# A change to a kernel

A Trainium2 kernel in raw Bass for eight cores. Each change is traced through the code before it is run; then its result is given, and at the end why.

## The inputs

From the reference program:

~~~python
D_MODEL = 1024
BATCH = 8
SEQ = 2048
DEPTH = 2
PLE_DIM = 256
EPS = 1e-6
MIX_W = D_MODEL
GLA_W = MIX_W // 2
DIL_W = MIX_W - GLA_W
GLA_HEADS = 4
GLA_DV = GLA_W // GLA_HEADS
GLA_DK = GLA_DV // 2
GLA_QK = GLA_HEADS * GLA_DK
GLA_LOWRANK = 16
GLA_TAU = 16.0
GLA_CHUNK = 16
DIL_HD = 64
DIL_HEADS = DIL_W // DIL_HD
DIL_PATTERNS = ((128, 1), (512, 4), (2048, 16))
BAND = 128
BLK = 128
REL_BUCKETS = 32
REL_MAX_DIST = 2048
D_FF = 4 * D_MODEL
NEG = -1e30
IN_SIZES = (GLA_QK, GLA_QK, GLA_W, GLA_W, GLA_LOWRANK, DIL_W, DIL_W, DIL_W)
IN_W = sum(IN_SIZES)
IN_SPLITS = tuple(int(c) for c in np.cumsum(IN_SIZES)[:-1])
def setup_inputs(seed: int = 0) -> dict:
    key = jax.random.key(seed)
    ks = jax.random.split(key, 20)
    nrm = lambda k, shape, s: jax.random.normal(k, shape, jnp.float32) * s
    gain = lambda k, shape: 1.0 + 0.05 * jax.random.normal(k, shape, jnp.float32)
    return {
        "x": nrm(ks[0], (BATCH, SEQ, D_MODEL), 1.0),
        "p": nrm(ks[1], (DEPTH, BATCH, SEQ, PLE_DIM), 1.0),
        "w_in": nrm(ks[2], (DEPTH, D_MODEL, IN_W), D_MODEL ** -0.5),
        "w_gla_a2": nrm(ks[3], (DEPTH, GLA_LOWRANK, GLA_QK), GLA_LOWRANK ** -0.5),
        "b_gla_a": nrm(ks[4], (DEPTH, GLA_QK), 0.1),
        "gla_norm_g": gain(ks[5], (DEPTH, GLA_DV)),
        "w_out": nrm(ks[6], (DEPTH, MIX_W, D_MODEL), MIX_W ** -0.5),
        "rel_bias": nrm(ks[7], (REL_BUCKETS, DIL_HEADS), 0.1),
        "pre_mix_g": gain(ks[8], (DEPTH, D_MODEL)),
        "post_mix_g": gain(ks[9], (DEPTH, D_MODEL)),
        "pre_mlp_g": gain(ks[10], (DEPTH, D_MODEL)),
        "post_mlp_g": gain(ks[11], (DEPTH, D_MODEL)),
        "w_mlp_in": nrm(ks[12], (DEPTH, D_MODEL, D_FF), D_MODEL ** -0.5),
        "w_mlp_out": nrm(ks[13], (DEPTH, D_FF, D_MODEL), D_FF ** -0.5),
        "w_ple_gate": nrm(ks[14], (DEPTH, D_MODEL, D_MODEL), D_MODEL ** -0.5),
        "w_ple_proj": nrm(ks[15], (DEPTH, PLE_DIM, D_MODEL), PLE_DIM ** -0.5),
    }
~~~

## The kernel

This version passes the check below. Parts that the changes do not touch are left out, as marked.

~~~python
import numpy as np
import concourse.bass as bass
import concourse.mybir as mybir
from concourse.bass_utils import run_bass_kernel_spmd
F32 = mybir.dt.float32
BF16 = mybir.dt.bfloat16
ALU = mybir.AluOpType
AF = mybir.ActivationFunctionType
SEQ = 2048
D = 1024
DEPTH = 2
IN_W = 3088
EPS = 1e-6
VROW = 768
LOADS_A = (("gv", 16), ("dq", 16), ("out", 16)) + tuple(("mlp%d" % i, 16) for i in range(16)) + (("gate", 16),)
LOADS_B = (("dk", 16), ("out", 16)) + tuple(("mlp%d" % i, 16) for i in range(16)) + (("gate", 16),)
def _load_value(loads, layer, name):
    total = sum(n for _, n in loads)
    upto = 0
    for nm, n in loads:
        upto += n
        if nm == name:
            return layer * total + upto
    raise KeyError(name)
def val_a(layer, name):
    return _load_value(LOADS_A, layer, name)
def val_b(layer, name):
    return _load_value(LOADS_B, layer, name)
NVD = 6
RES16 = [4 * (rho % 4) + rho // 4 for rho in range(16)]
def _att_doubles():
    stages = [(hh, m, 4) for hh in range(2) for m in range(4)]
    for hh in range(2):
        for c in range(4):
            if c > 0:
                kinds = [0, 1, 3, 2]
            elif hh == 0:
                kinds = [0, 1, 3]
            else:
                kinds = [1, 0, 3]
            stages += [(hh, c, kind) for kind in kinds]
    return [(stages[2 * j], stages[2 * j + 1]) for j in range(len(stages) // 2)]
DOUBLES = _att_doubles()
NDB = len(DOUBLES)
N16 = 4
def _unit_first(hh, c, kind):
    return kind != 4 and kind == (0 if (c > 0 or hh == 0) else 1)
def _unit_ends(hh, c, kind):
    return kind == (2 if c > 0 else 3)
UNIT_END = [j for hh in range(2) for c in range(4) for j, d in enumerate(DOUBLES)
            if any(s[0] == hh and s[1] == c and _unit_ends(*s) for s in d)]
PROJ_AT = [1, 3, 5, 7, 9, 11, 13, 15]
def _t5_bucket_np(dist):
    dist = np.asarray(dist, np.int64)
    d = np.maximum(dist, 1).astype(np.float32)
    large = 16 + (np.log(d / np.float32(16)) / np.float32(np.log(128.0)) * np.float32(16)).astype(np.int32)
    large = np.minimum(large, 31)
    return np.where(dist < 16, dist, large).astype(np.int64)
def _bias_tables():
# ... lines 60 to 63 left out
    i4 = np.array([4 * a + b for b in range(4) for a in range(32)])
    for (dil, prev, order) in [(1, True, i1), (1, False, i1), (4, True, i4), (4, False, i4), (16, False, np.arange(128))]:
        if prev:
            j = q + 128 - k
# ... lines 68 to 74 left out
def build(n_layers=DEPTH):
    nc = bass.Bass("TRN2", target_bir_lowering=False)
    def din(name, shape):
        return nc.dram_tensor(name, shape, F32, kind="ExternalInput").ap()
# ... lines 79 to 93 left out
    bias_d = din("bias_tab", [128, 5 * 8 * 128])
    ident_d = din("ident", [128, 128])
    caus_d = din("caus", [128, 128])
    out_d = nc.dram_tensor("out", [SEQ, D], F32, kind="ExternalOutput").ap()
    hs_d = nc.dram_tensor("h_between", [SEQ, D], F32).ap()
    vs_d = nc.dram_tensor("v_natural", [SEQ, VROW], BF16).ap()
    sb = nc.alloc_sbuf_tensor
    h = sb("h", [128, 16, D], F32)
    h_base = nc.sbuf_base - 16 * D * 4
    ident = sb("ident_sb", [128, 128], BF16)
    caus = sb("caus_sb", [128, 128], F32)
    onesf = sb("onesf", [128, 128], F32)
    gcols = sb("gcols", [128, DEPTH, 2, 8], F32)
    negb = sb("negb", [128, DEPTH, 2], F32)
    gng = sb("gng", [128, DEPTH], F32)
    ss = sb("ss", [128, 16], F32)
    sq = sb("sq", [128, 16], F32)
    rstd = sb("rstd", [128, 16], F32)
    epsc = sb("epsc", [128, 2], F32)
    junk = sb("junk", [128, D], BF16)
    xs = [sb("xs%d" % j, [128, D], BF16) for j in range(2)]
    tmp4 = sb("tmp4", [128, D], F32)
    tmp4_base = nc.sbuf_base - D * 4
    gbc = sb("gbc", [128, 1, D], F32)
    wbV = nc.alloc_sbuf_tensor_at("wbV", [128, 8, 512], BF16, offset=tmp4_base)
    Vn = nc.alloc_sbuf_tensor_at("Vn", [128, 2, 3, 16, 192], BF16, offset=h_base)
    biasM = nc.alloc_sbuf_tensor_at("biasM", [128, 5, 8, 128], BF16, offset=h_base + 36864)
    e16 = nc.alloc_sbuf_tensor_at("e16", [128, 2, SEQ], BF16, offset=h_base + 36864 + 10240)
    wbA = sb("wbA", [128, 8, 512], BF16)
    wbB = sb("wbB", [128, 8, 512], BF16)
    wbs = (wbA, wbB)
    ARENA = 112 * 1024
    arena = sb("arena", [128, ARENA], mybir.dt.uint8)
    base = nc.sbuf_base - ARENA
    base = base - base % 32
    cur = [base]
    def at(name, shape, dt):
        size = (4 if dt == F32 else 2)
        for n in shape[1:]:
            size *= n
        t = nc.alloc_sbuf_tensor_at(name, shape, dt, offset=cur[0])
        cur[0] += (size + 31) // 32 * 32
        assert cur[0] <= base + ARENA, (name, cur[0] - base)
        return t
    xnT = at("xnT", [128, 8, SEQ], BF16)
    mixT = at("mixT", [128, 8, SEQ], BF16)
    inner = cur[0]
    glrT = at("glrT", [128, SEQ], BF16)
    wa2 = at("wa2", [128, 256], BF16)
    qgz = at("qgz", [128, 2, SEQ], BF16)
# ... lines 144 to 172 left out
    PP = [nc.alloc_psum_tensor("pp%d" % i, [128, 1024], F32) for i in range(4)]
    def bank(i):
        return PP[i // 2][:, (i % 2) * 512:(i % 2) * 512 + 512]
    def bank_bf(i):
        return bank(i).bitcast(BF16).rearrange("p (a b) -> p a b", b=128)
    def S(name):
        return nc.alloc_semaphore(name)
    d_ident, d_caus, d_small, d_wa2, d_gbc, d_out = S("d_ident"), S("d_caus"), S("d_small"), S("d_wa2"), S("d_gbc"), S("d_out")
    d_x = [S("d_x%d" % g) for g in range(4)]
    d_wA, d_wB, d_wB0, d_wB1 = S("d_wA"), S("d_wB"), S("d_wB0"), S("d_wB1")
    d_wV, d_bias, d_vst, d_hs, d_pbf, d_wpp = S("d_wV"), S("d_bias"), S("d_vst"), S("d_hs"), S("d_pbf"), S("d_wpp")
    d_v = [S("d_v0"), S("d_v1")]
    d_h = [S("d_h%d" % t) for t in range(16)]
    p_tr, p_glr, p_gx, p_gq, p_gk, p_gv, p_kgT = S("p_tr"), S("p_glr"), S("p_gx"), S("p_gq"), S("p_gk"), S("p_gv"), S("p_kgT")
    p_att, p_kv, p_o, p_ssq, p_gg = S("p_att"), S("p_kv"), S("p_o"), S("p_ssq"), S("p_gg")
    p_v, p_dqk, p_qk, p_pv, p_unit, p_out = S("p_v"), S("p_dqk"), S("p_qk"), S("p_pv"), S("p_unit"), S("p_out")
    p_m1, p_m2, p_ptr, p_gate, p_proj = S("p_m1"), S("p_m2"), S("p_ptr"), S("p_gate"), S("p_proj")
    a_nss, a_nsq, a_xs, a_glr, a_e1, a_ln = S("a_nss"), S("a_nsq"), S("a_xs"), S("a_glr"), S("a_e1"), S("a_ln")
    a_Eq, a_t1, a_cc, a_alast, a_kg, a_gv, a_Sb = S("a_Eq"), S("a_t1"), S("a_cc"), S("a_alast"), S("a_kg"), S("a_gv"), S("a_Sb")
    a_osb, a_osq, a_oln, a_oex, a_silu = S("a_osb"), S("a_osq"), S("a_oln"), S("a_oex"), S("a_silu")
    a_exp, a_rln, a_rex = S("a_exp"), S("a_rln"), S("a_rex")
    a_ess, a_esq, a_hsq, a_fb, a_pT, a_hT, a_sg = S("a_ess"), S("a_esq"), S("a_hsq"), S("a_fb"), S("a_pT"), S("a_hT"), S("a_sg")
    v_init, v_nrc, v_xT, v_zero, v_scan, v_sub, v_qg = S("v_init"), S("v_nrc"), S("v_xT"), S("v_zero"), S("v_scan"), S("v_sub"), S("v_qg")
    v_kd, v_kgT, v_S0, v_Sf, v_att, v_orn, v_gmix = S("v_kd"), S("v_kgT"), S("v_S0"), S("v_Sf"), S("v_att"), S("v_orn"), S("v_gmix")
    v_one, v_vst, v_dq, v_dk, v_amix = S("v_one"), S("v_vst"), S("v_dq"), S("v_dk"), S("v_amix")
    v_erc, v_est, v_h, v_hid, v_hc, v_sgm, v_ple = S("v_erc"), S("v_est"), S("v_h"), S("v_hid"), S("v_hc"), S("v_sgm"), S("v_ple")
    def n_tr(l, u):
        return l * 48 + u + 1
    def query1(par, hh, nb):
        v = qT[64 * hh:64 * hh + 64, par, (nb // 4) * 512:(nb // 4) * 512 + 512].rearrange("p (r a) -> p r a", a=32)
        return v[:, :, 8 * (nb % 4):8 * (nb % 4) + 8]
    def query4(par, hh, c, r):
        return qT[64 * hh:64 * hh + 64, par, c * 512 + r * 128:c * 512 + (r + 1) * 128]
    def query16(par, hh, rho):
        v = qT[64 * hh:64 * hh + 64, par, :].rearrange("p (c q) -> p c q", c=4)
        return v[:, :, 32 * rho:32 * rho + 32]
    def mm_acc(ps, lhs_list, rhs_list):
        n = len(lhs_list)
        for i in range(n):
            ins = nc.tensor.matmul(ps, lhsT=lhs_list[i], rhs=rhs_list[i], start=(i == 0), stop=(i == n - 1))
        return ins
    def pe():
        nc.tensor.wait_ge(d_ident, 16)
        nc.tensor.wait_ge(v_init, 3)
        def front(l):
            def values(t):
                if t == 0:
                    nc.tensor.wait_ge(d_wV, 16 * (l + 1))
                    if l > 0:
                        nc.tensor.wait_ge(a_sg, l * 32)
                nc.tensor.wait_ge(v_xT, l * 32 + t + 1)
                if l * 16 + t >= 4:
                    nc.tensor.wait_ge(v_vst, l * 16 + t - 3)
                mm_acc(bank(t % 4), [xnT[:, dc, t * 128:(t + 1) * 128] for dc in range(8)],
                       [wbV[:, dc, :] for dc in range(8)]).then_inc(p_v, 1)
# ... lines 228 to 232 left out
        def transposes(l, u0, nt):
            for i in range(nt):
# ... lines 235 to 249 left out
                for dc in range(8):
                    ins = nc.tensor.transpose(out=pt[:, dc, :], in_=xs[j][:, dc * 128:(dc + 1) * 128], identity=ident[:, :])
                ins.then_inc(p_tr, 1)
        def gla(l):
            nc.tensor.wait_ge(v_zero, 2 * l + 2)
# ... lines 255 to 264 left out
            for pr in range(2):
                g = l * 2 + pr
                tile_gv = [0]
                def gv_tile():
                    t = tile_gv[0]
                    tile_gv[0] += 1
                    k = g * 16 + t
                    if t > 0:
                        nc.tensor.wait_ge(a_gv, k)
                    elif pr == 1:
                        nc.tensor.wait_ge(v_Sf, g * 16)
                    mm_acc(bank(7)[:, 0:256], [xnT[:, dc, t * 128:(t + 1) * 128] for dc in range(8)],
                           [wbA[:, dc, pr * 256:(pr + 1) * 256] for dc in range(8)]).then_inc(p_gv, 1)
                nc.tensor.wait_ge(d_wB0, 32 * (g + 1))
                for half in range(2):
                    tgs = (2 * half, 2 * half + 1)
                    for tg in tgs:
                        s_ = tg % 2
# ... lines 283 to 288 left out
                        nc.tensor.matmul(bank(s_), lhsT=wa2[:, pr * 128:(pr + 1) * 128], rhs=glrT[:, tg * 512:(tg + 1) * 512],
                                         start=True, stop=True).then_inc(p_gx, 1)
                    gv_tile()
                    for tg in tgs:
# ... lines 293 to 311 left out
                    for tg in tgs:
# ... lines 313 to 320 left out
                        for ch in range(4):
                            ins = nc.tensor.transpose(out=pt[:, ch, :], in_=kgT[:, s_, ch * 128:(ch + 1) * 128],
                                                      identity=ident[:, :])
                        ins.then_inc(p_kgT, 1)
                    for _ in range(2):
                        gv_tile()
                def chunk_a(n):
                    a2 = n % 2
                    csl = slice(n * 128, (n + 1) * 128)
                    nc.tensor.wait_ge(v_kd, g * 4 + n // 4 + 1)
                    nc.tensor.wait_ge(v_qg, 2 * (g * 4 + n // 4 + 1))
# ... lines 332 to 335 left out
                    for hh in range(2):
                        ins = nc.tensor.matmul(bank(2 + a2)[:, hh * 128:(hh + 1) * 128], lhsT=kdT[:, csl], rhs=qgz[:, hh, csl],
                                               start=True, stop=True, skip_group_check=True)
                    ins.then_inc(p_att, 1)
                    nc.tensor.wait_ge(a_kg, g * 4 + 4)
                    nc.tensor.wait_ge(a_gv, g * 16 + 16)
                    if n >= 2:
                        nc.tensor.wait_ge(v_Sf, g * 16 + n - 1)
                    nc.tensor.matmul(bank(6 + a2)[:, 0:256], lhsT=kg[:, n, :], rhs=gv[:, n, :], start=True,
                                     stop=True).then_inc(p_kv, 1)
                def chunk_b(n):
                    a2 = n % 2
                    csl = slice(n * 128, (n + 1) * 128)
                    nc.tensor.wait_ge(v_att, g * 16 + n + 1)
                    if n == 0:
# ... lines 351 to 356 left out
                    for hh in range(2):
                        ob = bank(4 + hh)[:, (n % 4) * 128:(n % 4 + 1) * 128]
                        nc.tensor.matmul(ob, lhsT=gv[:, n, hh * 128:(hh + 1) * 128], rhs=attm[:, a2, hh, :],
                                         start=True, stop=False, skip_group_check=True)
                        nc.tensor.matmul(ob, lhsT=Sb[:, n % 3, hh * 128:(hh + 1) * 128], rhs=qgz[:, hh, csl],
                                         start=False, stop=True, skip_group_check=True).then_inc(p_o, 1)
                def epi_ssq(tg):
                    for hh in range(2):
                        k = g * 8 + tg * 2 + hh
                        nc.tensor.wait_ge(a_osq, k + 1)
                        if tg == 0:
                            nc.tensor.wait_ge(a_e1, g * 4 + 4)
                        else:
                            nc.tensor.wait_ge(a_silu, k - 1)
                        nc.tensor.matmul(bank(hh), lhsT=onesf[:, :], rhs=scr[:, hh, 1, :], start=True,
                                         stop=True).then_inc(p_ssq, 1)
                def epi_gg(tg):
                    nc.tensor.wait_ge(d_wB1, 16 * (5 * l + 1 + 2 * (pr + 1)))
                    for hh in range(2):
                        k = g * 8 + tg * 2 + hh
                        nc.tensor.wait_ge(a_oln, k + 1)
                        mm_acc(bank(hh), [wbB[:, dc, (2 + hh) * 128:(3 + hh) * 128] for dc in range(8)],
                               [xnT[:, dc, tg * 512:(tg + 1) * 512] for dc in range(8)]).then_inc(p_gg, 1)
# ... lines 380 to 390 left out
                epi_gg(3)
        def dilated(l):
            nc.tensor.wait_ge(a_silu, (l * 2 + 2) * 8)
            nc.tensor.wait_ge(a_osb, (l * 2 + 2) * 8)
            nc.tensor.wait_ge(v_Sf, (l * 2 + 2) * 16)
            nc.tensor.wait_ge(d_wA, val_a(l, "dq"))
            nc.tensor.wait_ge(d_wB, val_b(l, "dk"))
            def project(pr, j):
                n = (l * 4 + pr) * 8 + j
                tsl = slice((j // 2) * 512, (j // 2 + 1) * 512)
                if n >= 2 and j % 2 == 0:
                    nc.tensor.wait_ge(v_dq, n // 2)
                elif n >= 2:
                    nc.tensor.wait_ge(v_dk, 3 * (n // 2))
                mm_acc(bank(6 + j % 2), [wbs[j % 2][:, dc, pr * 128:(pr + 1) * 128] for dc in range(8)],
                       [xnT[:, dc, tsl] for dc in range(8)]).then_inc(p_dqk, 1)
            def logits(pr, j):
                b = l * 4 + pr
                par = b % 2
                g = b * NDB + j
                if g >= 2:
                    nc.tensor.wait_ge(a_exp, g - 1)
                if j == 0:
                    nc.tensor.wait_ge(v_dq, (b + 1) * 4)
                    nc.tensor.wait_ge(v_dk, (b + 1) * 12)
                for half in range(2):
                    hh, c, kind = DOUBLES[j][half]
                    lb = bank(2 * (g % 2) + half)
                    lo = 128 if (kind == 0 and c == 0) else 0
                    head = 2 * pr + hh
                    nc.tensor.matmul(lb[:, lo:512], lhsT=ident[:, :],
                                     rhs=biasM[:, kind, head, :].unsqueeze(1).to_broadcast([128, (512 - lo) // 128, 128]),
                                     start=True, stop=False, skip_group_check=True)
                    for i in range(lo // 128, 4):
                        if kind == 4:
                            kt, kb, qs = kT16, RES16[4 * c + i], query16(par, hh, 4 * c + i)
                        elif kind < 2:
                            kt, kb, qs = kT1, 4 * c + i - 1 + kind, query1(par, hh, 4 * c + i)
                        else:
                            kt, kb, qs = kT4, 4 * (c - 3 + kind) + i, query4(par, hh, c, i)
                        ks = kt[64 * hh:64 * hh + 64, par, kb * 128:(kb + 1) * 128]
                        ins = nc.tensor.matmul(lb[:, i * 128:(i + 1) * 128], lhsT=ks, rhs=qs, start=False, stop=(i == 3),
                                               skip_group_check=True)
                ins.then_inc(p_qk, 1)
            def weighted(pr, j):
                b = l * 4 + pr
                n = b * (NDB - N16) + j - N16
                if j == N16:
                    nc.tensor.wait_ge(d_v[pr % 2], NVD * 16 * (l * 2 + pr // 2 + 1))
                nc.tensor.wait_ge(a_exp, b * NDB + j + 1)
                for half in range(2):
                    hh, c, kind = DOUBLES[j][half]
                    k = b * 8 + hh * 4 + c
                    ob = bank(4 + k % 2)
                    first = _unit_first(hh, c, kind)
                    if first and k >= 2:
                        nc.tensor.wait_ge(v_amix, k - 1)
                    for i in range(1 if (kind == 0 and c == 0) else 0, 4):
                        if kind < 2:
                            vt = Vn[:, pr % 2, 0, 4 * c + i - 1 + kind, 64 * hh:64 * hh + 128]
                            oc = ob.rearrange("p (r a) -> p r a", a=32)[:, :, 8 * i:8 * i + 8]
                        else:
                            vt = Vn[:, pr % 2, 1, 4 * (c - 3 + kind) + i, 64 * hh:64 * hh + 128]
                            oc = ob[:, i * 128:(i + 1) * 128]
                        ins = nc.tensor.matmul(oc, lhsT=vt, rhs=ebf[:, n % 3, half * 512 + i * 128:half * 512 + (i + 1) * 128],
                                               start=first, stop=False, skip_group_check=True)
                        first = False
                    if half == 1:
                        ins.then_inc(p_pv, 1)
                    if _unit_ends(hh, c, kind):
                        for rho in range(16):
                            ins = nc.tensor.matmul(ob[:, 32 * rho:32 * rho + 32], lhsT=Vn[:, pr % 2, 2, RES16[rho], 64 * hh:64 * hh + 128],
                                                   rhs=e16[:, hh, rho * 128 + 32 * c:rho * 128 + 32 * c + 32],
                                                   start=False, stop=(rho == 15), skip_group_check=True)
                        ins.then_inc(p_unit, 1)
            for j in range(8):
                project(0, j)
            nc.tensor.wait_ge(d_bias, 16 * (l + 1))
            for pr in range(4):
                for j in range(NDB):
                    logits(pr, j)
                    if j > N16:
                        weighted(pr, j - 1)
                    elif j == 0 and pr > 0:
                        weighted(pr - 1, NDB - 1)
                    if pr < 3 and j in PROJ_AT:
                        project(pr + 1, PROJ_AT.index(j))
            weighted(3, NDB - 1)
        def out_proj(l):
            nc.tensor.wait_ge(d_wA, val_a(l, "out"))
            nc.tensor.wait_ge(d_wB, val_b(l, "out"))
            nc.tensor.wait_ge(v_amix, (l * 4 + 4) * 8)
            nc.tensor.wait_ge(v_gmix, (l * 2 + 2) * 8)
            for t in range(16):
                pp = PP[t % 2]
                if t >= 2:
                    nc.tensor.wait_ge(v_est, l * 32 + t - 1)
                for nb_ in range(2):
                    for kc in range(8):
                        ins = nc.tensor.matmul(pp[:, nb_ * 512:(nb_ + 1) * 512], lhsT=mixT[:, kc, t * 128:(t + 1) * 128],
                                               rhs=wbs[nb_][:, kc, :], start=(kc == 0), stop=(kc == 7))
                ins.then_inc(p_out, 1)
        def mlp(l):
            def up(hf):
# ... lines 495 to 512 left out
            def down(hf):
                nc.tensor.wait_ge(v_hid, (l * 2 + hf + 1) * 64)
                for cb in range(8):
# ... lines 516 to 522 left out
                    for g4 in range(2):
# ... lines 524 to 527 left out
                        for tt in range(4):
                            t = g4 * 4 + tt
                            ins = mm_acc(bank(b)[:, tt * 128:(tt + 1) * 128], [hidT[:, fc, t * 128:(t + 1) * 128] for fc in range(32)],
                                         [wv[:, fc, :] for fc in range(32)])
                        ins.then_inc(p_m2, 1)
            transposes(l, 16, 8)
            up(0)
# ... lines 535 to 538 left out
        def ple(l):
# ... lines 540 to 542 left out
            for t in range(16):
# ... lines 544 to 546 left out
                for kc in range(2):
                    ins = nc.tensor.transpose(out=pt[:, kc, :], in_=pbf[:, t, kc * 128:(kc + 1) * 128], identity=ident[:, :])
                ins.then_inc(p_ptr, 1)
            for hf in range(2):
                transposes(l, 32 + 8 * hf, 8)
# ... lines 552 to 580 left out
    def act():
        act_ = nc.scalar.activation
        nc.scalar.wait_ge(v_init, 3)
        def norm(l, u0, t0, nt, q):
            for i in range(nt):
# ... lines 586 to 593 left out
                if l * 32 + u0 + i > 0:
                    nc.scalar.wait_ge(a_nss, l * 32 + u0 + i)
                    if l > 0 or u0 > 0:
                        nc.scalar.wait_ge(a_ess, l * 32 + (16 if u0 > 0 else 0))
                act_(out=junk[:, :], in_=h[:, t, :], func=AF.Square, accum_out=ss[:, t:t + 1]).then_inc(a_nss, 1)
            nc.scalar.wait_ge(a_nss, l * 32 + u0 + nt)
            act_(out=sq[:, t0:t0 + nt], in_=ss[:, t0:t0 + nt], func=AF.Sqrt, scale=1.0 / D, bias=epsc[:, 0:1]).then_inc(a_nsq, 1)
            nc.scalar.wait_ge(v_nrc, l * 3 + q + 1)
            for i in range(nt):
# ... lines 603 to 609 left out
        def gla(l):
# ... lines 611 to 613 left out
            for pr in range(2):
                g = l * 2 + pr
                tile_gv = [0]
                def gv_copy():
                    t = tile_gv[0]
                    tile_gv[0] += 1
                    nc.scalar.wait_ge(p_gv, g * 16 + t + 1)
                    nc.scalar.copy(out=gv[:, t, :], in_=bank(7)[:, 0:256]).then_inc(a_gv, 1)
# ... lines 622 to 624 left out
                for half in range(2):
# ... lines 626 to 634 left out
                    for tg in tgs:
                        s_ = tg % 2
                        nc.scalar.wait_ge(a_e1, g * 4 + tg + 1)
                        act_(out=scr[:, s_, 0, :], in_=scr[:, s_, 0, :], func=AF.Ln, scale=1.0, bias=epsc[:, 1:2]).then_inc(a_ln, 1)
                    gv_copy()
                    for tg in tgs:
                        s_ = tg % 2
                        nc.scalar.wait_ge(v_scan, 4 * (g * 4 + tg + 1))
                        act_(out=scr[:, s_, 2, :], in_=scr[:, s_, 1, :], func=AF.Exp, scale=-1.0 / 16.0).then_inc(a_Eq, 1)
                    gv_copy()
                    for tg in tgs:
                        s_ = tg % 2
                        nc.scalar.wait_ge(v_sub, g * 4 + tg + 1)
                        act_(out=scr[:, s_, 0, :], in_=scr[:, s_, 0, :], func=AF.Exp, scale=1.0 / 16.0).then_inc(a_t1, 1)
                    gv_copy()
                    for tg in tgs:
                        s_ = tg % 2
                        nc.scalar.wait_ge(a_Eq, g * 4 + tg + 1)
                        act_(out=scr[:, s_, 1, :], in_=scr[:, s_, 1, :], func=AF.Exp, scale=1.0 / 16.0).then_inc(a_cc, 1)
                    gv_copy()
                    for tg in tgs:
# ... lines 656 to 665 left out
                def state(n):
                    nc.scalar.wait_ge(v_Sf, g * 16 + n + 1)
                    if n >= 2:
                        nc.scalar.wait_ge(p_o, g * 32 + 2 * (n - 1))
                    elif n == 1 and pr == 1:
                        nc.scalar.wait_ge(p_o, g * 32)
                    nc.scalar.copy(out=Sb[:, (n + 1) % 3, :], in_=Sf[:, :]).then_inc(a_Sb, 1)
                def epi_copy(tg):
                    for hh in range(2):
                        k = g * 8 + tg * 2 + hh
                        nc.scalar.wait_ge(p_o, g * 32 + 8 * (tg + 1))
                        if tg == 0:
                            nc.scalar.wait_ge(v_kgT, g * 4 + 4)
                        else:
                            nc.scalar.wait_ge(v_gmix, k - 1)
                        nc.scalar.copy(out=scr[:, hh, 0, :], in_=bank(4 + hh)).then_inc(a_osb, 1)
                def epi_square(tg):
                    for hh in range(2):
                        k = g * 8 + tg * 2 + hh
                        nc.scalar.wait_ge(a_osb, k + 1)
                        act_(out=scr[:, hh, 1, :], in_=scr[:, hh, 0, :], func=AF.Square).then_inc(a_osq, 1)
                def epi_ln(tg):
                    for hh in range(2):
                        k = g * 8 + tg * 2 + hh
                        nc.scalar.wait_ge(p_ssq, k + 1)
                        act_(out=scr[:, hh, 1, :], in_=bank(hh), func=AF.Ln, scale=1.0 / 128.0, bias=epsc[:, 0:1]).then_inc(a_oln, 1)
                def epi_exp(tg):
                    for hh in range(2):
                        k = g * 8 + tg * 2 + hh
                        nc.scalar.wait_ge(a_oln, k + 1)
                        act_(out=scr[:, hh, 1, :], in_=scr[:, hh, 1, :], func=AF.Exp, scale=-0.5).then_inc(a_oex, 1)
                def epi_silu(tg):
                    for hh in range(2):
                        k = g * 8 + tg * 2 + hh
                        nc.scalar.wait_ge(p_gg, k + 1)
                        act_(out=scr[:, hh, 2, :], in_=bank(hh), func=AF.Silu).then_inc(a_silu, 1)
                state(0)
                for n in range(16):
# ... lines 704 to 706 left out
                    if tg >= 0 and n % 4 == 0:
                        epi_square(tg)
                    if tg >= 0 and n % 4 == 1:
                        epi_ln(tg)
                        epi_exp(tg)
                    if tg >= 0 and n % 4 == 3:
                        epi_silu(tg)
                    if n % 4 == 3:
                        epi_copy(n // 4)
                epi_square(3)
                epi_ln(3)
                epi_exp(3)
                epi_silu(3)
        def dilated(l):
            nc.scalar.wait_ge(v_gmix, (l * 2 + 2) * 8)
            nc.scalar.wait_ge(p_o, (l * 2 + 2) * 32)
            def exponential(pr, j):
                b = l * 4 + pr
                g = b * NDB + j
                hh, c, kind = DOUBLES[j][0]
                lo = 128 if (kind == 0 and c == 0) else 0
                nc.scalar.wait_ge(p_qk, g + 1)
                if kind == 4:
                    if b > 0:
                        nc.scalar.wait_ge(p_unit, (b - 1) * 8 + 4 * hh + 4)
                    dst = e16[:, hh, c * 512:c * 512 + 1024]
                else:
                    n = b * (NDB - N16) + j - N16
                    if n >= 3:
                        nc.scalar.wait_ge(p_pv, n - 2)
                    dst = ebf[:, n % 3, :]
                act_(out=dst[:, lo:1024], in_=PP[g % 2][:, lo:1024], func=AF.Exp).then_inc(a_exp, 1)
            def inverse(pr, unit):
                k = (l * 4 + pr) * 8 + unit
                hh = unit // 4
                up = slice(64 * hh, 64 * hh + 64)
                sp_ = slice(64 * (1 - hh), 64 * (1 - hh) + 64)
                nc.scalar.wait_ge(p_unit, k + 1)
                if k >= 2:
                    nc.scalar.wait_ge(v_amix, k - 1)
                act_(out=rs[up, k % 2, :], in_=bank(4 + k % 2)[sp_, :], func=AF.Ln).then_inc(a_rln, 1)
                nc.scalar.wait_ge(a_rln, k + 1)
                act_(out=rs[up, k % 2, :], in_=rs[up, k % 2, :], func=AF.Exp, scale=-1.0).then_inc(a_rex, 1)
            for pr in range(4):
                for j in range(NDB):
                    exponential(pr, j)
                    if j - 2 in UNIT_END:
                        inverse(pr, UNIT_END.index(j - 2))
                    if j == 1 and pr > 0:
                        inverse(pr - 1, 7)
            inverse(3, 7)
        def epilogue(src, l, i, t):
            nc.scalar.wait_ge(a_nss, l * 32 + (16 if i < 16 else 32))
            if l * 32 + i > 0:
                nc.scalar.wait_ge(a_ess, l * 32 + i)
            act_(out=junk[:, :], in_=src, func=AF.Square, accum_out=ss[:, t:t + 1]).then_inc(a_ess, 1)
            nc.scalar.wait_ge(a_ess, l * 32 + i + 1)
            act_(out=sq[:, t:t + 1], in_=ss[:, t:t + 1], func=AF.Sqrt, scale=1.0 / D, bias=epsc[:, 0:1]).then_inc(a_esq, 1)
        def out_proj(l):
            nc.scalar.wait_ge(v_nrc, l * 3 + 1)
            for t in range(16):
                nc.scalar.wait_ge(p_out, l * 16 + t + 1)
                epilogue(PP[t % 2][:, :], l, t, t)
        def mlp(l):
            def up(hf):
                for fb in range(8):
                    for q in range(8):
# ... lines 774 to 780 left out
                        if hf == 1 and q == 0 and fb > 0:
                            nc.scalar.wait_ge(v_h, l * 32 + 16 + fb)
                        act_(out=sqr[:, b % 2, :], in_=bank(b), func=AF.Square).then_inc(a_hsq, 1)
                    if hf == 1:
                        epilogue(fbuf[:, fb, :], l, 16 + fb, fb)
            def down(hf):
                for cb in range(8):
                    for g4 in range(2):
                        k = (l * 2 + hf) * 16 + cb * 2 + g4
                        nc.scalar.wait_ge(p_m2, k + 1)
                        if hf == 0 and cb == 0 and g4 == 0:
                            nc.scalar.wait_ge(p_out, l * 16 + 16)
                        if hf == 1 and cb == 0:
                            nc.scalar.wait_ge(v_h, l * 32 + 16 + (4 if g4 == 0 else 8))
                        nc.scalar.copy(out=fbuf[:, g4 * 4:(g4 + 1) * 4, cb * 128:(cb + 1) * 128],
                                       in_=bank(4 + g4).rearrange("p (t c) -> p t c", c=128)).then_inc(a_fb, 1)
# ... lines 797 to 806 left out
        def ple(l):
# ... lines 808 to 811 left out
            for hf in range(2):
# ... lines 813 to 818 left out
                for t8 in range(8):
                    t = 8 * hf + t8
                    for nb_ in range(2):
                        k = (l * 16 + t) * 2 + nb_
                        nc.scalar.wait_ge(p_gate, k + 1)
                        if t > 0:
                            nc.scalar.wait_ge(v_ple, k - 1)
                        act_(out=sgm[:, nb_, :], in_=bank((t % 2) * 2 + nb_), func=AF.Sigmoid).then_inc(a_sg, 1)
        for l in range(n_layers):
            norm(l, 0, 0, 16, 0)
# ... lines 829 to 833 left out
    def dve():
# ... lines 835 to 840 left out
        def values(l, t):
            nc.vector.wait_ge(p_v, l * 16 + t + 1)
            v.tensor_copy(out=Vst[:, t, :].rearrange("p (i o e) -> p i o e", o=3, e=64)[:, :, 0:3:2, :],
                          in_=bank(t % 4).rearrange("p (i o e) -> p i o e", o=2, e=64)).then_inc(v_vst, 1)
        def norm(l, u0, t0, nt, q, gcol):
            nc.vector.wait_ge(a_nsq, l * 3 + q + 1)
            v.reciprocal(out=rstd[:, t0:t0 + nt], in_=sq[:, t0:t0 + nt]).then_inc(v_nrc, 1)
            for i in range(nt):
                u = u0 + i
                c0 = (u if u0 == 0 else i) * 128
                dst = xnT if u0 == 0 else x2T
                if u0 == 0 and i > 0:
                    values(l, i - 1)
                nc.vector.wait_ge(p_tr, n_tr(l, u))
                v.tensor_tensor(out=dst[:, :, c0:c0 + 128], in0=bank_bf(6 + u % 2),
                                in1=gcol.unsqueeze(2).to_broadcast([128, 8, 128]), op=ALU.mult).then_inc(v_xT, 1)
        def gla(l):
            if l > 0:
# ... lines 859 to 861 left out
            for pr in range(2):
# ... lines 863 to 867 left out
                for half in range(2):
                    tgs = (2 * half, 2 * half + 1)
                    for tg in tgs:
# ... lines 871 to 874 left out
                        for ch in range(4):
                            csl = slice(ch * 128, (ch + 1) * 128)
                            v.tensor_tensor_scan(out=scr[:, s_, 1, csl], data0=onesf[:, :], data1=scr[:, s_, 0, csl], initial=0.0,
                                                 op0=ALU.mult, op1=ALU.add).then_inc(v_scan, 1)
                    for tg in tgs:
                        s_ = tg % 2
                        cc3 = scr[:, s_, 1, :].rearrange("p (a b) -> p a b", b=128)
                        nc.vector.wait_ge(v_scan, 4 * (g * 4 + tg + 1))
                        v.tensor_tensor(out=scr[:, s_, 0, :].rearrange("p (a b) -> p a b", b=128), in0=cc3,
                                        in1=cc3[:, :, 127:128].to_broadcast([128, 4, 128]), op=ALU.subtract).then_inc(v_sub, 1)
                    for tg in tgs:
                        s_ = tg % 2
# ... lines 887 to 889 left out
                        for hh in range(2):
                            ps_ = slice(hh * 64, hh * 64 + 64)
                            v.scalar_tensor_tensor(out=qgz[ps_, hh, tsl], in0=bank(2 + s_)[ps_, :], scalar=0.125,
                                                   in1=scr[ps_, s_, 2, :], op0=ALU.mult, op1=ALU.mult).then_inc(v_qg, 1)
                    for tg in tgs:
                        s_ = tg % 2
                        tsl = slice(tg * 512, (tg + 1) * 512)
                        nc.vector.wait_ge(a_cc, g * 4 + tg + 1)
                        nc.vector.wait_ge(p_gk, g * 4 + tg + 1)
                        v.tensor_tensor(out=kdT[:, tsl], in0=bank(4 + s_), in1=scr[:, s_, 1, :], op=ALU.mult).then_inc(v_kd, 1)
                    for tg in tgs:
                        s_ = tg % 2
                        nc.vector.wait_ge(a_t1, g * 4 + tg + 1)
                        if half > 0:
                            nc.vector.wait_ge(p_kgT, g * 4 + tg - 1)
                        v.tensor_tensor(out=kgT[:, s_, :], in0=bank(4 + s_), in1=scr[:, s_, 0, :], op=ALU.mult).then_inc(v_kgT, 1)
                v.memset(Sf[:, :], 0.0).then_inc(v_S0, 1)
                v.memset(Sb[:, 0, :], 0.0).then_inc(v_S0, 1)
                def chunk_a(n):
# ... lines 909 to 912 left out
                    v.tensor_tensor(out=attm[:, a2, :, :], in0=bank(2 + a2)[:, 0:256].rearrange("p (a b) -> p a b", b=128),
                                    in1=caus[:, :].unsqueeze(1).to_broadcast([128, 2, 128]), op=ALU.mult).then_inc(v_att, 1)
                    nc.vector.wait_ge(p_kv, g * 16 + n + 1)
                    nc.vector.wait_ge(a_alast, g * 4 + 4)
# ... lines 917 to 921 left out
                    v.scalar_tensor_tensor(out=Sf[:, :], in0=Sf[:, :], scalar=alast[:, n:n + 1], in1=bank(6 + a2)[:, 0:256],
                                           op0=ALU.mult, op1=ALU.add).then_inc(v_Sf, 1)
                def epi_norm(tg):
                    for hh in range(2):
                        k = g * 8 + tg * 2 + hh
                        nc.vector.wait_ge(a_oex, k + 1)
                        v.tensor_tensor(out=scr[:, hh, 0, :], in0=scr[:, hh, 0, :], in1=scr[:, hh, 1, :],
                                        op=ALU.mult).then_inc(v_orn, 1)
                def epi_mix(tg):
                    tsl = slice(tg * 512, (tg + 1) * 512)
                    nc.vector.wait_ge(d_vst, 64 * (l + 1))
                    for hh in range(2):
                        k = g * 8 + tg * 2 + hh
                        nc.vector.wait_ge(a_silu, k + 1)
                        nc.vector.wait_ge(v_orn, k + 1)
                        v.scalar_tensor_tensor(out=mixT[:, 2 * pr + hh, tsl], in0=scr[:, hh, 0, :], scalar=gng[:, l:l + 1],
                                               in1=scr[:, hh, 2, :], op0=ALU.mult, op1=ALU.mult).then_inc(v_gmix, 1)
# ... lines 939 to 951 left out
        def dilated(l):
            nc.vector.wait_ge(p_o, (l * 2 + 2) * 32)
            nc.vector.wait_ge(v_gmix, (l * 2 + 2) * 8)
            nc.vector.wait_ge(a_Sb, (l * 2 + 2) * 16)
            def project(pr, j):
                b = l * 4 + pr
                n = b * 8 + j
                tsl = slice((j // 2) * 512, (j // 2 + 1) * 512)
                nc.vector.wait_ge(p_dqk, n + 1)
                src = bank(6 + j % 2)
                if j % 2 == 0:
                    v.tensor_scalar(out=qT[:, b % 2, tsl].rearrange("p (r b a) -> p r b a", b=4, r=4),
                                    in0=src.rearrange("p (a b r) -> p r b a", b=4, r=4), scalar1=0.125, scalar2=None,
                                    op0=ALU.mult).then_inc(v_dq, 1)
                else:
                    c = j // 2
                    v.tensor_copy(out=kT16[:, b % 2, :].rearrange("p (s i) -> p s i", s=16)[:, :, 32 * c:32 * c + 32],
                                  in_=src.rearrange("p (a s) -> p s a", s=16)).then_inc(v_dk, 1)
                    v.tensor_copy(out=kT1[:, b % 2, tsl], in_=src).then_inc(v_dk, 1)
                    v.tensor_copy(out=kT4[:, b % 2, tsl].rearrange("p (r i) -> p r i", r=4),
                                  in_=src.rearrange("p (i r) -> p r i", r=4)).then_inc(v_dk, 1)
            def mix(pr, unit):
                k = (l * 4 + pr) * 8 + unit
                hh, c = unit // 4, unit % 4
                up = slice(64 * hh, 64 * hh + 64)
                nc.vector.wait_ge(a_rex, k + 1)
                v.tensor_tensor(out=mixT[up, 4 + pr, c * 512:(c + 1) * 512].rearrange("p (a b r) -> p r b a", b=4, r=4),
                                in0=bank(4 + k % 2)[up, :].rearrange("p (r b a) -> p r b a", b=4, r=4),
                                in1=rs[up, k % 2, :].rearrange("p (r b a) -> p r b a", b=4, r=4), op=ALU.mult).then_inc(v_amix, 1)
            for j in range(8):
                project(0, j)
            for pr in range(4):
                for j in range(NDB):
                    if pr < 3 and j in PROJ_AT:
                        project(pr + 1, PROJ_AT.index(j))
                    if j - 2 in UNIT_END:
                        mix(pr, UNIT_END.index(j - 2))
                    if j == 1 and pr > 0:
                        mix(pr - 1, 7)
            mix(3, 7)
        def epilogue(src, l, i, t):
            k = l * 32 + i
            nc.vector.wait_ge(a_esq, k + 1)
            v.reciprocal(out=rstd[:, t:t + 1], in_=sq[:, t:t + 1]).then_inc(v_erc, 1)
            nc.vector.wait_ge(v_erc, k + 1)
            if k > 0:
                nc.vector.wait_ge(v_h, k)
            if i < 16:
                nc.vector.wait_ge(d_h[t], 16 * (l + 1))
            v.scalar_tensor_tensor(out=tmp4[:, :], in0=src, scalar=rstd[:, t:t + 1], in1=gbc[:, 0, :], op0=ALU.mult,
                                   op1=ALU.mult).then_inc(v_est, 1)
            nc.vector.wait_ge(v_est, k + 1)
            v.tensor_tensor(out=h[:, t, :], in0=h[:, t, :], in1=tmp4[:, :], op=ALU.add).then_inc(v_h, 1)
        def out_proj(l):
            nc.vector.wait_ge(d_gbc, 16 * (2 * l + 1))
            if l > 0:
                nc.vector.wait_ge(v_hid, l * 128)
            for t in range(16):
                epilogue(PP[t % 2][:, :], l, t, t)
        def mlp(l):
            def up(hf):
# ... lines 1013 to 1034 left out
        def ple(l):
            nc.vector.wait_ge(a_xs, (l + 1) * 32)
            for hf in range(2):
# ... lines 1038 to 1043 left out
                for t8 in range(8):
                    t = 8 * hf + t8
                    for nb_ in range(2):
                        k = (l * 16 + t) * 2 + nb_
                        csl = slice(nb_ * 512, (nb_ + 1) * 512)
                        nc.vector.wait_ge(a_sg, k + 1)
                        nc.vector.wait_ge(p_proj, k + 1)
                        v.tensor_tensor(out=sgm[:, nb_, :], in0=bank(4 + t % 2), in1=sgm[:, nb_, :], op=ALU.mult).then_inc(v_sgm, 1)
                        nc.vector.wait_ge(v_sgm, k + 1)
                        v.tensor_tensor(out=h[:, t, csl], in0=h[:, t, csl], in1=sgm[:, nb_, :], op=ALU.add).then_inc(v_ple, 1)
        for l in range(n_layers):
            if l > 0:
# ... lines 1056 to 1065 left out
    def pool():
        dma = nc.gpsimd.dma_start
        def cols(w_ap, c0, n):
            return w_ap[:, c0:c0 + n].rearrange("(kc p) c -> p kc c", p=128)
        def gla_first(l):
            if l > 0:
                nc.gpsimd.wait_ge(p_gate, l * 32)
            dma(out=wbB[:, :, 256:384], in_=cols(w_in_d[l], 1536, 128)).then_inc(d_wB1, 16)
            dma(out=wbB[:, :, 0:128], in_=cols(w_in_d[l], 0, 128)).then_inc(d_wB0, 16)
            dma(out=wbB[:, :, 128:256], in_=cols(w_in_d[l], 256, 128)).then_inc(d_wB0, 16)
            dma(out=wbA[:, :, :], in_=cols(w_in_d[l], 512, 512)).then_inc(d_wA, 16)
        dma(out=ident[:, :], in_=ident_d).then_inc(d_ident, 16)
        dma(out=wbV[:, :, :], in_=cols(w_in_d[0], 2576, 512)).then_inc(d_wV, 16)
        gla_first(0)
        for l in range(n_layers):
# ... lines 1081 to 1084 left out
            if l > 0:
                nc.gpsimd.wait_ge(d_hs, 256 * l)
            dma(out=biasM[:, :, :, :], in_=bias_d.rearrange("p (k h q) -> p k h q", k=5, h=8)).then_inc(d_bias, 16)
            for pr in range(2):
                g = l * 2 + pr
# ... lines 1090 to 1193 left out
_CONST = {}
def _consts():
    if not _CONST:
        kinds = _bias_tables()
        _CONST['idx'] = np.stack([k[0] for k in kinds], 0)
        _CONST['valid'] = np.stack([k[1] for k in kinds], 0)
        _CONST['ident'] = np.eye(128, dtype=np.float32)
        kk = np.arange(128)
        _CONST['caus'] = (kk[:, None] <= kk[None, :]).astype(np.float32)
    return _CONST
# ... lines 1204 to 1228 left out
~~~

## The check

Each version is built for the chip and then run in the instruction-level simulator with its race detector on. The run must end, and the outputs must be finite and agree with the reference within bounds. A version can fail by a data race, a semaphore race, a deadlock, NaN or inf, wrong values, a read of memory that it has not written, or a refusal by the build. The simulator fills memory that was never written with NaN and refuses most reads of bytes that still belong to an earlier tile.

## Change 1, to the kernel above

~~~diff
--- before.py
+++ after.py
@@ -119,6 +119,7 @@
     Vn = nc.alloc_sbuf_tensor_at("Vn", [128, 2, 3, 16, 192], BF16, offset=h_base)
     biasM = nc.alloc_sbuf_tensor_at("biasM", [128, 5, 8, 128], BF16, offset=h_base + 36864)
     e16 = nc.alloc_sbuf_tensor_at("e16", [128, 2, SEQ], BF16, offset=h_base + 36864 + 10240)
+    lgb = nc.alloc_sbuf_tensor_at("lgb", [128, 2, 1024], F32, offset=h_base + 36864 + 10240 + 8192)
     wbA = sb("wbA", [128, 8, 512], BF16)
     wbB = sb("wbB", [128, 8, 512], BF16)
     wbs = (wbA, wbB)
@@ -194,6 +195,7 @@
     a_ess, a_esq, a_hsq, a_fb, a_pT, a_hT, a_sg = S("a_ess"), S("a_esq"), S("a_hsq"), S("a_fb"), S("a_pT"), S("a_hT"), S("a_sg")
     v_init, v_nrc, v_xT, v_zero, v_scan, v_sub, v_qg = S("v_init"), S("v_nrc"), S("v_xT"), S("v_zero"), S("v_scan"), S("v_sub"), S("v_qg")
     v_kd, v_kgT, v_S0, v_Sf, v_att, v_orn, v_gmix = S("v_kd"), S("v_kgT"), S("v_S0"), S("v_Sf"), S("v_att"), S("v_orn"), S("v_gmix")
+    v_lgb = S("v_lgb")
     v_one, v_vst, v_dq, v_dk, v_amix = S("v_one"), S("v_vst"), S("v_dq"), S("v_dk"), S("v_amix")
     v_erc, v_est, v_h, v_hid, v_hc, v_sgm, v_ple = S("v_erc"), S("v_est"), S("v_h"), S("v_hid"), S("v_hc"), S("v_sgm"), S("v_ple")
     def n_tr(l, u):
@@ -409,7 +411,7 @@
                 par = b % 2
                 g = b * NDB + j
                 if g >= 2:
-                    nc.tensor.wait_ge(a_exp, g - 1)
+                    nc.tensor.wait_ge(v_lgb, g - 1)
                 if j == 0:
                     nc.tensor.wait_ge(v_dq, (b + 1) * 4)
                     nc.tensor.wait_ge(v_dk, (b + 1) * 12)
@@ -417,10 +419,6 @@
                     hh, c, kind = DOUBLES[j][half]
                     lb = bank(2 * (g % 2) + half)
                     lo = 128 if (kind == 0 and c == 0) else 0
-                    head = 2 * pr + hh
-                    nc.tensor.matmul(lb[:, lo:512], lhsT=ident[:, :],
-                                     rhs=biasM[:, kind, head, :].unsqueeze(1).to_broadcast([128, (512 - lo) // 128, 128]),
-                                     start=True, stop=False, skip_group_check=True)
                     for i in range(lo // 128, 4):
                         if kind == 4:
                             kt, kb, qs = kT16, RES16[4 * c + i], query16(par, hh, 4 * c + i)
@@ -429,7 +427,7 @@
                         else:
                             kt, kb, qs = kT4, 4 * (c - 3 + kind) + i, query4(par, hh, c, i)
                         ks = kt[64 * hh:64 * hh + 64, par, kb * 128:(kb + 1) * 128]
-                        ins = nc.tensor.matmul(lb[:, i * 128:(i + 1) * 128], lhsT=ks, rhs=qs, start=False, stop=(i == 3),
+                        ins = nc.tensor.matmul(lb[:, i * 128:(i + 1) * 128], lhsT=ks, rhs=qs, start=True, stop=True,
                                                skip_group_check=True)
                 ins.then_inc(p_qk, 1)
             def weighted(pr, j):
@@ -465,7 +463,6 @@
                         ins.then_inc(p_unit, 1)
             for j in range(8):
                 project(0, j)
-            nc.tensor.wait_ge(d_bias, 16 * (l + 1))
             for pr in range(4):
                 for j in range(NDB):
                     logits(pr, j)
@@ -725,7 +722,7 @@
                 g = b * NDB + j
                 hh, c, kind = DOUBLES[j][0]
                 lo = 128 if (kind == 0 and c == 0) else 0
-                nc.scalar.wait_ge(p_qk, g + 1)
+                nc.scalar.wait_ge(v_lgb, g + 1)
                 if kind == 4:
                     if b > 0:
                         nc.scalar.wait_ge(p_unit, (b - 1) * 8 + 4 * hh + 4)
@@ -735,7 +732,7 @@
                     if n >= 3:
                         nc.scalar.wait_ge(p_pv, n - 2)
                     dst = ebf[:, n % 3, :]
-                act_(out=dst[:, lo:1024], in_=PP[g % 2][:, lo:1024], func=AF.Exp).then_inc(a_exp, 1)
+                act_(out=dst[:, lo:1024], in_=lgb[:, g % 2, lo:1024], func=AF.Exp).then_inc(a_exp, 1)
             def inverse(pr, unit):
                 k = (l * 4 + pr) * 8 + unit
                 hh = unit // 4
@@ -970,6 +967,26 @@
                     v.tensor_copy(out=kT1[:, b % 2, tsl], in_=src).then_inc(v_dk, 1)
                     v.tensor_copy(out=kT4[:, b % 2, tsl].rearrange("p (r i) -> p r i", r=4),
                                   in_=src.rearrange("p (i r) -> p r i", r=4)).then_inc(v_dk, 1)
+            def biased(pr, j):
+                g = (l * 4 + pr) * NDB + j
+                nc.vector.wait_ge(p_qk, g + 1)
+                if g >= 2:
+                    nc.vector.wait_ge(a_exp, g - 1)
+                if DOUBLES[j][0][2] == 4:
+                    v.tensor_tensor(out=lgb[:, g % 2, :].rearrange("p (i q) -> p i q", q=128),
+                                    in0=PP[g % 2][:, :].rearrange("p (i q) -> p i q", q=128),
+                                    in1=biasM[:, 4, 2 * pr + DOUBLES[j][0][0], :].unsqueeze(1).to_broadcast([128, 8, 128]),
+                                    op=ALU.add).then_inc(v_lgb, 1)
+                else:
+                    for half in range(2):
+                        hh, c, kind = DOUBLES[j][half]
+                        lo = 128 if (kind == 0 and c == 0) else 0
+                        csl = slice(512 * half + lo, 512 * half + 512)
+                        ins = v.tensor_tensor(out=lgb[:, g % 2, csl].rearrange("p (i q) -> p i q", q=128),
+                                              in0=PP[g % 2][:, csl].rearrange("p (i q) -> p i q", q=128),
+                                              in1=biasM[:, kind, 2 * pr + hh, :].unsqueeze(1).to_broadcast([128, (512 - lo) // 128, 128]),
+                                              op=ALU.add)
+                    ins.then_inc(v_lgb, 1)
             def mix(pr, unit):
                 k = (l * 4 + pr) * 8 + unit
                 hh, c = unit // 4, unit % 4
@@ -980,14 +997,19 @@
                                 in1=rs[up, k % 2, :].rearrange("p (r b a) -> p r b a", b=4, r=4), op=ALU.mult).then_inc(v_amix, 1)
             for j in range(8):
                 project(0, j)
+            nc.vector.wait_ge(d_bias, 16 * (l + 1))
             for pr in range(4):
                 for j in range(NDB):
-                    if pr < 3 and j in PROJ_AT:
-                        project(pr + 1, PROJ_AT.index(j))
-                    if j - 2 in UNIT_END:
-                        mix(pr, UNIT_END.index(j - 2))
-                    if j == 1 and pr > 0:
+                    biased(pr, j)
+                    if pr < 3 and j - 1 in PROJ_AT:
+                        project(pr + 1, PROJ_AT.index(j - 1))
+                    if j - 3 in UNIT_END:
+                        mix(pr, UNIT_END.index(j - 3))
+                    if j == 0 and pr > 0:
+                        mix(pr - 1, 6)
+                    if j == 2 and pr > 0:
                         mix(pr - 1, 7)
+            mix(3, 6)
             mix(3, 7)
         def epilogue(src, l, i, t):
             k = l * 32 + i
~~~

### Trace

1. Hunks, in order.
- `lgb`: F32 [128, 2, 1024] at `h_base + 36864 + 10240 + 8192`, inside `h`.
- `v_lgb`: a new semaphore.
- `logits`: the wait moves from `a_exp` to `v_lgb, g - 1`. The ident×biasM matmul goes, and each key matmul becomes `start=True, stop=True` (banks 0-3).
- PE drops its `d_bias` wait.
- `exponential` waits `v_lgb, g + 1` and reads `lgb[:, g % 2, lo:1024]`.
- DVE gains `biased`, which reads PP[0..1] and biasM and writes lgb.
- The DVE loop waits `d_bias`, then runs `biased(pr, j)`. Projections move to `j - 1`, mixes to `j - 3`, with unit 6 at the next j = 0 and unit 7 at j = 2. `mix(3, 6)` joins the tail.

2. Space. Vn takes 2·3·16·192·2 = 36864 bytes, biasM 5·8·128·2 = 10240 and e16 2·2048·2 = 8192. So lgb starts at 55296 and, with 2·1024·4 = 8192 bytes, ends at 63488. `h` holds 65536. lgb clears the three printed overlays and lies on h tiles 13 (upper half), 14 and 15 (lower half). The growth of the allocator is zero.

3. Is anything still using those h bytes when `biased` first writes? For l > 0 the gpsimd queue does `wait_ge(d_hs, 256 * l)` before the biasM load that raises `d_bias`. DVE waits `d_bias, 16 * (l + 1)` before the first `biased`, so all 16 spills of 16 have landed. The ACT norm reads of h precede the xs tiles, hence `p_tr`, which DVE waited for in its norm. The same chain covers l = 0, where h holds x. The start is ordered.

4. Is anything writing h before lgb is finished with? The epilogue waits `d_h[t], 16 * (l + 1)` for every t, so all tiles are reloaded. The reload's gate is in the left-out part. If it sits on the last `p_unit` or `v_amix`, lgb is finished: the last unit follows `weighted(3, 18)`, which waits `a_exp` for j = 18, and that exp follows `v_lgb`. Tiles 14 and 15 were not overlaid before, so an earlier gate for them would have been legal then. The printed lines do not show one, and this remains the open item.

5. The removed PE wait on `d_bias`: what else did it order? biasM is no longer read by PE. e16 is written by ACT over h, formerly behind `p_qk` and so behind `d_bias`. Now ACT waits `v_lgb, g + 1`, and DVE waited `d_bias` first. Vn keeps its own `d_v` wait.

6. The matmul flags. Each key matmul writes its own 128 columns once. The Trainium skill's PSUM page says `first_mm` clears the bits of a bank but not the data, and overwrites its own output. Four such groups in a bank therefore leave four complete products, and none is accumulated into later. With kind 0, c = 0, columns 0-127 are unwritten. Do those stages always fall in half 0? The 38 stages give NDB = 19: index 8 is (0,0,0), double 4 half 0, and index 24 is (1,0,0), double 12 half 0. `biased` uses csl 128:512 (384 = 3·128), and `exponential` starts at lo = 128. No unwritten lgb byte is read. In double 11 the halves use different row halves (hh 0, then 1), but write different banks.

7. Operands of `biased`. There is one PSUM input (fp32), one bf16 SBUF input with a broadcast middle dimension, and fp32 output to SBUF; all start at partition 0. Kind 4 fills [128, 8, 128] from head `2 * pr + hh`. Doubles 0-3 pair m = 0,1 and 2,3 of one hh, so one table serves both halves. Other doubles choose kind and hh per half. The old identity product gave biasM[k, q] in each 128-block, and so does the broadcast add.

8. Slots and counts. At g = 0, PE writes PP[0], DVE waits `p_qk` 1, writes lgb slot 0 and raises `v_lgb` to 1; ACT waits 1. At g = 2, PE waits `v_lgb` 1, so PP[0] has been read; DVE waits `a_exp` 1, so slot 0 has been read. At the last g = 151, PE waits 150 and DVE waits `a_exp` 150, which are doubles up to 149 in both cases.
In the two-instruction branch only the second add increments. Does its completion cover the first? The Trainium skill calls the VectorE queue strict FIFO and says an engine-attached update fires on completion; the VectorE page adds that the next op starts when the pipe empties, with cases where one not held starts earlier. The two adds write and read disjoint halves, with the same kind of operands and the same start partitions, so one may start close behind the other, though both run in order through one pipe. A detector that wanted an increment per instruction would object here. The printed code has no rule against it, but this is a residual doubt.

9. Unit ends, by hand: UNIT_END = [5, 7, 9, 11, 12, 14, 16, 18]. New mixes fall at j = 8, 10, 12, 14, 15, 17, then next j = 0 and j = 2. Unit 6 would need j = 19, which does not exist, so nothing is mixed twice, and order is kept for `v_amix`.

10. Does the later mix close a cycle with PE? Unit 2 begins in double 7 half 1, and `weighted(7)` waits for mix 0. DVE does mix 0 at j = 8 after `biased(8)`, which needs `logits(8)`; PE issues `logits(8)` before `weighted(7)`. Unit 3 (double 9) needs mix 1 at j = 10, behind `logits(10)`, again issued before `weighted(9)`. Unit 4 (double 11) needs mix 2 at 12; unit 5 (13) needs mix 3 at 14; unit 6 (15) needs mix 4 at 15; unit 7 (17) needs mix 5 at 17. All lie at or before j + 1. Next block: unit 0 in double 4 needs the previous unit 6, mixed at j = 0; unit 1 in double 5 needs unit 7, mixed at j = 2.

11. ACT against DVE. Mix 0 at DVE j = 8 needs inverse 0, issued by ACT after exp(7), which needs `biased(7)`. Inverse 4 at j = 14 waits for mix 2 (DVE j = 12). Inverse 7 is issued at next j = 1, before mix 7 at DVE j = 2. For e16, exp at j = 2 of the next block waits for all eight units; `weighted(pr - 1, 18)` is issued at PE j = 0 and needs only the previous block's exp. None of these turns back on itself.

12. Projections. PE issues one at j = P, and DVE drains it after `biased(P + 1)`. PE's project m waits for m - 2, drained after `biased(PROJ_AT[m] - 1)`, whose logits were issued earlier. The last drain is at j = 16 < 19, before the next block's `v_dq`/`v_dk` waits.

13. Weighing. No certain fault appears in the arithmetic, the counts or the queues. The riskiest new access is the lgb write over h tiles 13-15: its start is closed by `nc.vector.wait_ge(d_bias, 16 * (l + 1))`, its end by an unseen reload gate. A race there, or over the two-add increment, is the next likeliest result. The forecast is a pass.

Verdict before the run: it passes the check (chance of passing: 77 in 100).

### Result

The version passed the check. It also gave the right result on a Trainium2 chip.

## Why change 1 passed

A near version deadlocked:

~~~text
DeadlockException: Deadlock detected!
simulate(): machine quiescent with 5 timeline(s) still parked — deadlock:
  Core 0: PE waits for DVE, DVE waits for PE.
  Core 0: PE is stuck at I-2325 (EventSemaphore, just before kernel.py:453): v_amix (Sem208) is 7 and must be >= 8. DVE I-24396 (TensorTensor, kernel.py:995) would add 1, but comes 13 instructions after I-24383, where DVE is stuck; 48 more instructions would add to it.
  Core 0: DVE is stuck at I-24383 (EventSemaphore, just before kernel.py:985): p_qk (Sem152) is 26 and must be >= 27. PE I-2338 (Matmult, kernel.py:430) would add 1, but comes 13 instructions after I-2325, where PE is stuck; 125 more instructions would add to it.
[cut]
~~~

From that version to this one:

~~~diff
--- before.py
+++ after.py
@@ -1006,6 +1006,9 @@
                     if j - 3 in UNIT_END:
                         mix(pr, UNIT_END.index(j - 3))
+                    if j == 0 and pr > 0:
+                        mix(pr - 1, 6)
                     if j == 2 and pr > 0:
                         mix(pr - 1, 7)
+            mix(3, 6)
             mix(3, 7)
         def epilogue(src, l, i, t):
~~~

The easiest place to break is the mix schedule. `biased` puts DVE one double behind PE, so mixes move to `j - 3 in UNIT_END`. Recounted, UNIT_END is [5, 7, 9, 11, 12, 14, 16, 18], giving mixes at j = 8, 10, 12, 14, 15, 17. Unit 6 would fall at j = 19, outside NDB = 19. `mix(pr - 1, 6)` at the next block's j = 0 and `mix(3, 6)` in the tail keep it.

Without these lines block 0 gives only seven increments: units 0 to 5, and unit 7 at j = 2. In block 1, `weighted(1, 5)` opens unit 1, k = 9, so it waits `v_amix` 8. The message shows 7. PE has issued `logits` up to j = 6, g = 25, hence `p_qk` 26. DVE stands in `biased(1, 7)`, g = 26, needing 27. The eighth mix is unit 0 of block 1, due at j = 8, behind that wait. Each queue holds what the other needs.

In the passing version unit 6 is mixed at j = 0 and unit 7 at j = 2, so `v_amix` reaches 8 before `weighted(1, 5)`, which follows `logits(1, 6)`. The rule comes from the code and the message: counted waits on in-order queues need every increment issued ahead of the wait that blocks it.

The trace in hindsight. The forecast was right. Step 9 decided it, with step 10: it saw that unit 6 "would need j = 19, which does not exist" and placed it at the next j = 0. The near version shows this line carrying the run.

Step 12 is false: project m - 2 is not "drained after `biased(PROJ_AT[m] - 1)`". PROJ_AT steps by 2 and DVE drains one double later, so it is PROJ_AT[m] - 3; the conclusion survives.

Step 4 rested on a left-out reload gate, and step 8 doubted one increment covering two adds. The detector raised neither, and the chip run gave the right result, which shows no fault but does not print the gate.

To carry over. When an added stage delays a consumer's schedule inside a fixed-length loop, list the trip at which every item now falls, and for each that runs past the last trip find the line that issues it before the first counted wait that includes it.
